# A change to a kernel

A Trainium2 kernel in Tile. Each change is traced through the code before it is run; then its result is given, and at the end why.

## The inputs

From the reference program:

~~~python
D_MODEL = 2048
BATCH = 1
SEQ = 256
DEPTH = 1
N_META = 16
D_MIX = 2 * D_MODEL
D_CONV = D_MIX // 2
CONV_GROUPS = 16
SHORT_CONV_W = 3
D_SSM = D_MIX - D_CONV
SSM_HEAD_DIM = 64
SSM_HEADS = D_SSM // SSM_HEAD_DIM
SSM_GROUPS = 8
SSM_HEADS_PER_GROUP = SSM_HEADS // SSM_GROUPS
SSM_STATE = 128
SSM_CONV_W = 4
CHUNK = 128
SSD_FRONT_PAD = CHUNK - N_META
D_XBC = D_SSM + 2 * SSM_GROUPS * SSM_STATE
D_IN_PROJ = 3 * D_CONV + D_SSM + D_XBC + SSM_HEADS
D_FF = 4 * D_MODEL
EPS = 1e-6
DT_MIN = 1e-3
DT_MAX = 1e-1
kernel_name = "hymba_shortconv_ssd_hybrid_layer"
_first_inputs = setup_inputs
_narrow_inputs = setup_inputs
~~~

The reference program's inputs, by name, type and shape:

~~~text
x: float32 [1, 256, 2048]
meta_tokens: float32 [16, 2048]
w_in: float32 [1, 2048, 12320]
short_conv_w: float32 [1, 3, 2048]
conv_norm_g: float32 [1, 2048]
ssm_conv_w: float32 [1, 4, 4096]
ssm_conv_b: float32 [1, 4096]
dt_bias: float32 [1, 32]
a_log: float32 [1, 32]
d_skip: float32 [1, 32]
ssm_norm_g: float32 [1, 2048]
w_out: float32 [1, 4096, 2048]
pre_mix_g: float32 [1, 2048]
post_mix_g: float32 [1, 2048]
pre_mlp_g: float32 [1, 2048]
post_mlp_g: float32 [1, 2048]
w_ff1: float32 [1, 2048, 8192]
w_ff2: float32 [1, 8192, 2048]
~~~

## The kernel

This version passes the check below.

~~~python
from contextlib import ExitStack
import numpy as np
import concourse.bass as bass
import concourse.tile as tile
from concourse import mybir
from concourse._compat import with_exitstack
F32 = mybir.dt.float32
F32R = mybir.dt.float32r
BF16 = mybir.dt.bfloat16
AF = mybir.ActivationFunctionType
ALU = mybir.AluOpType
AX = mybir.AxisListType
P = 128
D = 2048
SEQ = 256
META = 16
T = SEQ + META
KD = D // P
DFF = 4 * D
NFF = DFF // P
NCONV = 16
NGRP = 8
EPS = 1e-6
O_B, O_C, O_V, O_Z, O_X = 0, 2048, 4096, 6144, 8192
O_SB, O_SC, O_DT = 10240, 11264, 12288
V_G0, V_G2, V_GCN, V_GSN, V_SCW, V_CW, V_CB, V_DSK, V_DTB, V_AL = (
    0, 16, 32, 48, 64, 112, 240, 272, 288, 289)
NV = 290
C_ID, C_MASK, C_REP, C_SEL, C_M4, C_OZ, C_HOT, C_NS = (
    0, 128, 256, 384, 392, 396, 397, 403)
NCST = 787
def bc(ap, axis, shape):
    return ap.unsqueeze(axis).broadcast_to(shape)
@with_exitstack
def hymba_layer(ctx: ExitStack, tc: tile.TileContext, ht, x, meta, vec, cst, g1, g3,
                w_in, w_out, w_ff1, w_ff2, out):
    nc = tc.nc
    PSUM = bass.MemoryType.PSUM
    mm = nc.tensor.matmul
    tr = nc.tensor.transpose
    stt = nc.vector.scalar_tensor_tensor
    ts = nc.vector.tensor_scalar
    mul = nc.vector.tensor_mul
    act = nc.scalar.activation
    const = ctx.enter_context(tc.tile_pool(name="const", bufs=1))
    ring = ctx.enter_context(tc.tile_pool(name="ring", bufs=3))
    yctx = ctx.enter_context(ExitStack())
    nrm = yctx.enter_context(tc.tile_pool(name="nrm", bufs=1, side="right"))
    pm = ctx.enter_context(tc.tile_pool(name="pm", bufs=4, space=PSUM))
    pa = ctx.enter_context(tc.tile_pool(name="pa", bufs=3, space=PSUM))
    pn = ctx.enter_context(tc.tile_pool(name="pn", bufs=1, space=PSUM))
    def banks(i):
        if i % 2 == 0:
            return [pm.tile([P, 512], F32, tag="mm", name="mm") for _ in range(4)]
        return ([pa.tile([P, 512], F32, tag="aux", name="mm") for _ in range(3)]
                + [pn.tile([P, 512], F32, tag="n", name="mm")])
    def auxbank():
        return pa.tile([P, 512], F32, tag="aux", name="aux")
    def rsqrt(r, v, t):
        act(t, v, AF.Sqrt)
        nc.vector.reciprocal(r, t)
        stt(t, r, -0.5, v, op0=ALU.mult, op1=ALU.mult)
        mul(t, t, r)
        stt(r, t, 1.5, r, op0=ALU.add, op1=ALU.mult)
    aux, clock = [], [0]
    def later(delay, fn):
        aux.append((clock[0] + delay, fn))
    def chain(steps):
        if steps:
            (delay, fn), rest = steps[0], steps[1:]
            def run():
                fn()
                chain(rest)
            later(delay, run)
    def pump():
        clock[0] += 1
        due = [a for a in aux if a[0] <= clock[0]]
        if due:
            first = min(due, key=lambda a: a[0])
            aux.remove(first)
            first[1]()
    def drain():
        while aux:
            pump()
    def kp(w, k0, nk, c0, n):
        return w[k0 * P:(k0 + nk) * P, c0:c0 + n].rearrange("(k p) n -> p k n", p=P)
    groups = []
    for q in range(4):
        conv, ssm = [("c", q), ("v", q), ("b", q)], [("s", 2 * q), ("s", 2 * q + 1)]
        groups += [("z", q)] + (conv + ssm if q == 0 else ssm + conv)
    pieces = []
    for kind, i in groups:
        for j in range(4):
            if kind == "s":
                segs = [(0, O_X + 256 * i, 256), (256, O_SB + P * i, P), (384, O_SC + P * i, P)]
            else:
                base = {"z": O_Z, "c": O_C, "v": O_V, "b": O_B}[kind]
                segs = [(0, base + 512 * i, 512)]
            pieces.append((4, [(d, d + n, kp(w_in, 4 * j, 4, c, n)) for d, c, n in segs]))
    k_out = [2 * (8 * half + 2 * q + i) for q in range(4) for half in range(2) for i in range(2)]
    k_ff = list(range(0, NFF, 2))
    base_out = len(pieces)
    pieces += [(2, [(0, 1024, kp(w_out, k, 2, 1024 * h, 1024))]) for h in range(2) for k in k_out]
    base_ff1 = len(pieces)
    pieces += [(4, [(0, 512, kp(w_ff1, 4 * j, 4, 512 * n, 512))]) for n in range(16) for j in range(4)]
    base_ff2 = len(pieces)
    pieces += [(2, [(0, 1024, kp(w_ff2, k, 2, 1024 * h, 1024))]) for h in range(2) for k in k_ff]
    parts = {}
    def fetch(i):
        nk = pieces[i][0]
        got = []
        for t, d, n in (("raw", F32, 3), ("wh", F32R, 3), ("wl", F32R, 2)):
            more = t == "wl" and i >= base_out and i % 3 == 2
            tile_ = (wl3 if more else ring).tile([P, 2048], d, tag=t, name=t, bufs=1 if more else n)
            got.append(tile_.rearrange("p (k n) -> p k n", k=nk))
        return got
    def rows_in(i, raw, ks):
        for lo, hi, src in pieces[i][1]:
            nc.sync.dma_start(raw[:, ks, lo:hi], src[:, ks])
    def halve(raw, wh, wl, ks):
        nc.scalar.copy(wh[:, ks], raw[:, ks])
        nc.vector.tensor_sub(wl[:, ks], raw[:, ks], wh[:, ks])
    def load(i):
        if i >= len(pieces) or i in parts:
            return
        nk = pieces[i][0]
        raw, wh, wl = fetch(i)
        rows_in(i, raw, slice(0, nk))
        step = 1 if base_ff1 < i < base_ff1 + 3 else nk // 2
        for k in range(0, nk, step):
            halve(raw, wh, wl, slice(k, k + step))
        parts[i] = (wh, wl)
    def piece(i):
        for d in range(3):
            load(i + d)
        return parts[i]
    vec_sb = const.tile([P, NV], F32, name="vec_sb")
    cst_sb = const.tile([P, NCST], F32, name="cst_sb")
    ident = cst_sb[:, C_ID:C_ID + P]
    ones = const.tile([P, P], F32, name="ones")
    nc.vector.memset(ones, 1.0)
    nsel = nrm.tile([P, 6, 64], F32R, name="nsel")
    hot = nrm.tile([P, 6, P], F32R, name="hot")
    rhl = nrm.tile([P, SEQ], F32R, name="rhl")
    def vcol(i):
        return vec_sb[:, i:i + 1]
    ybuf = yctx.enter_context(tc.tile_pool(name="ybuf", bufs=1, side="right"))
    yt = [ybuf.tile([P, 2, SEQ], F32, tag=f"y{i}", name=f"y{i}") for i in range(16)]
    def scratch(tag, dtype=F32):
        t = nrm.tile([P, 2, SEQ], dtype, tag=tag, name=tag)
        return t.rearrange("p a b -> p (a b)")
    quarters = {}
    def sumsq(q, y2, rows):
        sq, sqh, sql = scratch("sq"), scratch("sqh", F32R), scratch("sql", F32R)
        act(sq, y2.rearrange("p a b -> p (a b)"), AF.Square)
        nc.scalar.copy(sqh, sq)
        nc.vector.tensor_sub(sql, sq, sqh)
        def products():
            if q not in quarters:
                quarters[q] = [pn.tile([P, 512], F32, tag="n", name="nps"), 0]
            ps, n = quarters[q]
            for t in range(2):
                for s_ in (sqh, sql):
                    mm(ps[:64, :SEQ], lhsT=nsel[:, rows[t]], rhs=s_[:, t * SEQ:(t + 1) * SEQ],
                       start=(n == 0), stop=(n == 15))
                    n += 1
            quarters[q][1] = n
            if n == 16:
                norm_rows(q)
                chain([(8 if i == 0 else 1, lambda i=i: norm_apply(q, i)) for i in range(4)])
        later(5, products)
    def norm_rows(q):
        ps = quarters[q][0]
        v = scratch("nv")[:64, :SEQ]
        rt = scratch("nr")[:64]
        r, t = rt[:, :SEQ], rt[:, SEQ:]
        ts(v, ps[:64, :SEQ], EPS, None, op0=ALU.add)
        rsqrt(r, v, t)
        nc.vector.tensor_copy(rhl[:64], r)
        nc.vector.tensor_sub(rhl[32:64], r[32:64], rhl[32:64])
    def norm_apply(q, i):
        rb = auxbank()
        if i < 2:
            y2, gcol, slots = yt[2 * q + i], V_GCN + 4 * q + 2 * i, (2 * i, 2 * i + 1)
        else:
            y2, gcol, slots = yt[8 + 2 * q + i - 2], V_GSN + 4 * q + 2 * (i - 2), (2 + i,)
        for n, slot in enumerate(slots):
            mm(rb[:, n * SEQ:(n + 1) * SEQ], lhsT=hot[:, slot], rhs=rhl, start=True, stop=True)
        for t in range(2):
            n = t if i < 2 else 0
            stt(y2[:, t], y2[:, t], vcol(gcol + t), rb[:, n * SEQ:(n + 1) * SEQ],
                op0=ALU.mult, op1=ALU.mult)
    with ExitStack() as p1:
        xp = p1.enter_context(tc.tile_pool(name="xp", bufs=1, side="right"))
        sp = p1.enter_context(tc.tile_pool(name="sp", bufs=1))
        XH = [xp.tile([P, T], F32R, name=f"XH{k}") for k in range(KD)]
        XL = [xp.tile([P, T], F32R, name=f"XL{k}") for k in range(KD)]
        R0 = xp.tile([P, T], F32, name="R0")
        R0sq = xp.tile([P, T], F32, name="R0sq")
        dtt = xp.tile([P, 4, 32], F32, name="dtt")
        hlx = xp.tile([P, 2, P], F32, name="hlx")
        ah = xp.tile([P, 2, 4, P], F32R, name="ah")
        idb = xp.tile([P, P], BF16, name="idb")
        mkb = xp.tile([P, 4, P], BF16, name="mkb")
        xs0 = sp.tile([P, 2, T], F32, tag="xs", name="hs0", bufs=2)
        hs = [xs0[:, 0], xs0[:, 1]] + [yt[k].rearrange("p a b -> p (a b)")[:, :T] for k in range(2, KD)]
        wdt = sp.tile([P, 2, 256], F32, tag="xd", name="wdt").rearrange("p a b -> p (a b)")
        warm = xp.tile([P, 1], F32, name="warm")
        act(warm, ones[:, 0:1], AF.Square)
        nc.sync.dma_start(vec_sb, vec)
        nc.gpsimd.dma_start(cst_sb, cst)
        nc.gpsimd.dma_start(wdt.rearrange("p (k n) -> p k n", k=KD), kp(w_in, 0, KD, O_DT, 32))
        rq = xp.tile([P, 3, 3], F32, name="rq")
        def split_input(k):
            if k % 4 == 0:
                first.append(fetch(k // 4))
                parts[k // 4] = first[-1][1:]
            one = slice(k % 4, k % 4 + 1)
            nc.sync.dma_start(hs[k], ht[k * P:(k + 1) * P, :])
            rows_in(k // 4, first[-1][0], one)
            halve(*first[-1], one)
            act(XH[k], hs[k], AF.Copy, scale=vcol(V_G0 + k))
            stt(XL[k], hs[k], vcol(V_G0 + k), XH[k].bitcast(F32), op0=ALU.mult, op1=ALU.subtract)
        first = []
        def norm_input(k):
            xg = sp.tile([P, T], F32, tag="acc", name="xg", bufs=3)
            stt(xg, hs[k], vcol(V_G0 + k), R0, op0=ALU.mult, op1=ALU.mult)
            nc.scalar.copy(XH[k], xg)
            nc.vector.tensor_sub(XL[k], xg, XH[k])
        def input_norms():
            v, r, t = rq[:, 0], rq[:, 1], rq[:, 2]
            nc.vector.memset(v, 0.0)
            for i, (src, n) in enumerate(((meta, META), (x[:P], P), (x[P:], P))):
                xn = ring.tile([P, 2048], F32, tag="raw", name="xn")[:n]
                nc.sync.dma_start(xn, src)
                act(xn, xn, AF.Square, accum_out=v[:n, i:i + 1])
            ts(v, v, 1.0 / D, EPS, op0=ALU.mult, op1=ALU.add)
            rsqrt(r, v, t)
            dg = sp.tile([P, T], F32, tag="th", name="dg", bufs=2)
            ps = auxbank()
            for i, (lo, n) in enumerate(((0, META), (META, P), (META + P, P))):
                ts(dg[:n, lo:lo + n], ident[:n, :n], r[:n, i:i + 1], None, op0=ALU.mult)
                mm(ps[:, lo:lo + n], lhsT=ones[:n], rhs=dg[:n, lo:lo + n], start=True, stop=True)
            nc.scalar.copy(R0, ps[:, :T])
            act(R0sq, R0, AF.Square)
        def small(tag, dtype=F32):
            if tag not in ("e", "d", "sts"):
                return scratch(tag, dtype)
            shape = [P, 2, 256] if tag == "sts" else [P, 4, P]
            t = sp.tile(shape, dtype, tag=tag, name="dt_" + tag, bufs=1 if tag == "sts" else 2)
            return t.rearrange("p a b -> p (a b)")
        dts = {}
        def dt_proj():
            wdh = small("sqh", F32R)
            wdl = small("sql", F32R)
            nc.scalar.copy(wdh, wdt)
            nc.vector.tensor_sub(wdl, wdt, wdh)
            dp = auxbank()
            for k in range(KD):
                ks = slice(32 * k, 32 * (k + 1))
                mm(dp[:32, :T], lhsT=wdh[:, ks], rhs=XH[k], start=(k == 0), stop=False)
                mm(dp[:32, :T], lhsT=wdh[:, ks], rhs=XL[k], start=False, stop=False)
                mm(dp[:32, :T], lhsT=wdl[:, ks], rhs=XH[k], start=False, stop=(k == KD - 1))
            dv = small("sts")[:32, :T]
            mul(dv, dp[:32, :T], R0[:32])
            ts(dv, dv, vec_sb[:32, V_DTB:V_DTB + 1], None, op0=ALU.add)
            dts["dv"] = dv
        def dt_softplus(step):
            if step == 0:
                dts.update(zip(("e", "s", "q", "p", "dt"),
                               (small(n)[:32, :T] for n in ("sq", "nv", "nr", "e", "d"))))
            v, e, s_, q_, p_, dt_ = (dts[n] for n in ("dv", "e", "s", "q", "p", "dt"))
            if step == 0:
                stt(e, v, -1.0, v, op0=ALU.mult, op1=ALU.max)
                act(e, e, AF.Exp, scale=-1.0)
                ts(q_, e, 2.0, None, op0=ALU.add)
                nc.vector.reciprocal(q_, q_)
            elif step == 1:
                mul(s_, e, q_)
                mul(q_, s_, s_)
                ts(p_, q_, 1.0 / 15.0, None, op0=ALU.mult)
            elif step < 5:
                for n in ((13, 11), (9, 7), (5, 3))[step - 2]:
                    stt(p_, p_, 1.0 / n, q_, op0=ALU.add, op1=ALU.mult)
            else:
                stt(p_, p_, 1.0, s_, op0=ALU.add, op1=ALU.mult)
                ts(v, v, 0.0, None, op0=ALU.max)
                stt(dt_, p_, 2.0, v, op0=ALU.mult, op1=ALU.add)
        def dt_decay():
            dt_ = dts["dt"]
            one1 = small("nr")
            ad, acs = small("sq")[:32, :T], small("nv")
            nc.vector.memset(one1, 1.0)
            nc.vector.memset(acs, 0.0)
            an = sp.tile([32, 1], F32, tag="an", name="an")
            act(an, vec_sb[:32, V_AL:V_AL + 1], AF.Exp)
            ts(ad, dt_, an, -1.0, op0=ALU.mult, op1=ALU.mult)
            for a, b in ((0, META), (META, META + P), (META + P, T)):
                nc.vector.tensor_tensor_scan(acs[:32, a:b], one1[:32, :b - a], ad[:, a:b], 0.0,
                                             op0=ALU.mult, op1=ALU.add)
            dd = small("sts")[:32, :META + P]
            for a, b in ((0, META), (META, META + P)):
                act(dd[:, a:b], acs[:32, a:b], AF.Exp, bias=acs[:32, b - 1:b], scale=-1.0)
            mul(dd, dd, dt_[:, :META + P])
            dts.update(acs=acs, dd=dd)
        def dt_flip():
            dt_, dd = dts["dt"], dts["dd"]
            tq = auxbank()
            tr(tq[:, 0:32], dt_[:, META:META + P], ident[:32, :32])
            tr(tq[:, 32:64], dt_[:, META + P:T], ident[:32, :32])
            tr(tq[:, 64:96], dd[:, META:META + P], ident[:32, :32])
            tr(tq[:META, 96:128], dd[:, :META], ident[:32, :32])
            nc.vector.tensor_copy(dtt[:, 0:3].rearrange("p a b -> p (a b)"), tq[:, 0:96])
            nc.vector.tensor_copy(dtt[:META, 3], tq[:META, 96:128])
        def dt_stack():
            acs = dts["acs"]
            rep = auxbank()
            mm(rep[:, :SEQ], lhsT=cst_sb[:, C_REP:C_REP + P], rhs=acs[:, META:T], start=True, stop=True)
            ahi, alo = small("sqh", F32R)[:, :SEQ], small("sq")[:, :SEQ]
            nc.vector.tensor_copy(ahi, rep[:, :SEQ])
            nc.vector.tensor_sub(alo, rep[:, :SEQ], ahi)
            ahf = ahi.bitcast(F32)
            m4 = cst_sb[:, C_M4:C_M4 + 4]
            nc.vector.memset(hlx[0:64], 1.0)
            for c in range(2):
                cs = slice(P * c, P * (c + 1))
                ts(hlx[64:96, c], ahf[64:96, cs], -1.0, None, op0=ALU.mult)
                ts(hlx[96:128, c], alo[96:128, cs], -1.0, None, op0=ALU.mult)
                for lo, hi, src in ((0, 32, ahf), (32, 64, alo)):
                    mul(ah[lo:hi, c], bc(src[lo:hi, cs], 1, [32, 4, P]),
                                         bc(m4[lo:hi], 2, [32, 4, P]))
                for lo, hi in ((64, 96), (96, 128)):
                    nc.vector.tensor_copy(ah[lo:hi, c], bc(m4[lo:hi], 2, [32, 4, P]))
        def dt_consts():
            nc.vector.tensor_copy(idb, ident)
            nc.vector.tensor_copy(mkb, bc(cst_sb[:, C_MASK:C_MASK + P], 1, [P, 4, P]))
            ts(vec_sb[:, V_CW:V_DSK], vec_sb[:, V_CW:V_DSK], 0.5, None, op0=ALU.mult)
            nc.vector.tensor_copy(nsel.rearrange("p i m -> p (i m)"), cst_sb[:, C_NS:C_NS + 384])
            for i in range(6):
                nc.vector.tensor_copy(hot[:, i], cst_sb[:, C_HOT + i:C_HOT + i + 1].broadcast_to([P, P]))
            nc.vector.memset(rhl.bitcast(F32), 0.0)
        pers = p1.enter_context(tc.tile_pool(name="pers", bufs=1))
        xem, bmt = [], []
        for i in range(2):
            a = pers.tile([P, 256], F32, name=f"xem{i}")
            b = pers.tile([P, P], F32, name=f"bmt{i}")
            nc.gpsimd.memset(a, 0.0)
            nc.gpsimd.memset(b, 0.0)
            xem.append(a)
            bmt.append(b)
        def conv4(ps, ft, width, off, dst):
            n = off + width
            raw = sp.tile([P, T], F32, tag="ev", name="ev", bufs=2)
            nc.scalar.copy(raw[:, :n], ps)
            acc = sp.tile([P, T], F32, tag="acc", name="acc", bufs=3)[:, :width]
            th = sp.tile([P, T], F32, tag="th", name="th", bufs=2)[:, :width]
            act(acc, raw[:, off:n], AF.Identity, scale=vcol(V_CW + 96 + ft), bias=vcol(V_CB + ft))
            for k in (2, 1, 0):
                s = 3 - k
                a0 = max(0, s - off)
                stt(acc[:, a0:], raw[:, off - s + a0:n - s], vcol(V_CW + 32 * k + ft), acc[:, a0:],
                    op0=ALU.mult, op1=ALU.add)
            act(th, acc, AF.Tanh)
            stt(dst, th, 1.0, acc, op0=ALU.add, op1=ALU.mult)
        sz = {}
        def silu2(dst, z):
            th = sp.tile([P, T], F32, tag="th", name="th", bufs=2)
            act(th[:, :SEQ], z, AF.Tanh, scale=0.5)
            stt(dst, th[:, :SEQ], 1.0, z, op0=ALU.add, op1=ALU.mult)
        def first_gate(g, t):
            mul(sz[g][:, t], sz[g][:, t], R0[:, META:])
            silu2(sz[g][:, t], sz[g][:, t])
        def heads(ap):
            return ap.rearrange("p (h d) -> p h d", h=4)
        def ssd(g, xs, bf, cf):
            xe, bm = xem[g % 2], bmt[g % 2]
            sel = cst_sb[:, C_SEL + g:C_SEL + g + 1]
            xd = sp.tile([P, 2, 256], F32, tag="xd", name="xd")
            xe1 = sp.tile([P, 256], F32, tag="xe1", name="xe1")
            b1 = sp.tile([P, P], F32, tag="b1", name="b1")
            cb = sp.tile([P, 2, P], F32, tag="cb", name="cb")
            sts = sp.tile([P, 2, 256], F32, tag="sts", name="sts")
            es, ds = [], []
            got = {}
            def dts_of(i, n):
                return bc(dtt[:n, i, 4 * g:4 * g + 4], 2, [n, 4, 64])
            def flip_x():
                t1 = auxbank()
                for c in range(2):
                    for t in range(2):
                        tr(t1[:, (2 * c + t) * P:(2 * c + t + 1) * P],
                           xs[:, t, META + P * c:META + P * (c + 1)], ident)
                for c in range(2):
                    mul(heads(xd[:, c]), heads(t1[:, c * 256:(c + 1) * 256]), dts_of(c, P))
                mul(heads(xe1), heads(t1[:, 0:256]), dts_of(2, P))
            def flip_b():
                t2 = auxbank()
                for t in range(2):
                    tr(t2[:META, t * P:(t + 1) * P], xs[:, t, :META], ident)
                tr(t2[:META, 256:384], bf[:, :META], ident)
                tr(t2[:, 384:512], bf[:, META:META + P], ident)
                mul(heads(xe[:META]), heads(t2[:META, 0:256]), dts_of(3, META))
                nc.scalar.copy(bm[:META], t2[:META, 256:384])
                nc.scalar.copy(b1, t2[:, 384:512])
            def c_times_b():
                cbp = auxbank()
                for c in range(2):
                    mm(cbp[:, c * P:(c + 1) * P], lhsT=bf[:, META + P * c:META + P * (c + 1)],
                       rhs=cf[:, P * c:P * (c + 1)], start=True, stop=True)
                nc.scalar.copy(cb.rearrange("p a b -> p (a b)"), cbp[:, :256])
                lz = sp.tile([P, P], F32R, tag="lz", name="lz")
                ts(lz, cst_sb[:, C_OZ:C_OZ + 1].broadcast_to([P, P]), sel, None, op0=ALU.mult)
                got["lz"] = lz
            def states():
                s_ = auxbank()
                mm(s_[:, 0:256], lhsT=bm, rhs=xe, start=True, stop=True)
                mm(s_[:, 256:512], lhsT=b1, rhs=xe1, start=True, stop=True)
                nc.scalar.copy(sts[:, 0], s_[:, 0:256])
                mul(heads(sts[:, 1]), heads(sts[:, 0]), got["last"].unsqueeze(2).broadcast_to([P, 4, 64]))
                nc.vector.tensor_add(sts[:, 1], sts[:, 1], s_[:, 256:512])
            def from_start(c):
                def run():
                    pe = auxbank()
                    mm(pe, lhsT=got["lz"], rhs=ah[:, c].rearrange("p r l -> p (r l)"), start=True, stop=True)
                    e = sp.tile([P, 4, P], F32, tag="e", name="e", bufs=2)
                    act(e.rearrange("p r l -> p (r l)"), pe, AF.Exp)
                    es.append(e)
                    lg = sp.tile([P, P], F32R, tag="lg", name="lg", bufs=2)
                    ts(lg, hlx[:, c], sel, None, op0=ALU.mult)
                    got["lg"] = lg
                    if c == 0:
                        got["last"] = sp.tile([P, 4], F32, tag="last", name="last")
                        nc.scalar.copy(got["last"], e[:, :, P - 1])
                    mul(e, e, bc(cf[:, P * c:P * (c + 1)], 1, [P, 4, P]))
                return run
            def within(c):
                def run():
                    pd = auxbank()
                    mm(pd, lhsT=idb, rhs=mkb.rearrange("p r l -> p (r l)"), start=True, stop=False)
                    mm(pd, lhsT=got["lg"], rhs=ah[:, c].rearrange("p r l -> p (r l)"), start=False, stop=True)
                    d_ = sp.tile([P, 4, P], F32, tag="d", name="d_", bufs=2)
                    act(d_.rearrange("p r l -> p (r l)"), pd, AF.Exp)
                    ds.append(d_)
                    mul(d_, d_, bc(cb[:, c], 1, [P, 4, P]))
                return run
            def outputs(c):
                def run():
                    if c == 0:
                        got["y"] = auxbank()
                    yp = got["y"]
                    for t in range(2):
                        cols = slice(t * 256 + c * P, t * 256 + (c + 1) * P)
                        for first in (True, False):
                            for j in range(2):
                                r = 2 * t + j
                                hsl = slice(r * 64, (r + 1) * 64)
                                mm(yp[64 * j:64 * (j + 1), cols],
                                   lhsT=xd[:, c, hsl] if first else sts[:, c, hsl],
                                   rhs=ds[c][:, r] if first else es[c][:, r],
                                   start=first, stop=not first)
                return run
            def gate():
                y2 = yt[8 + g]
                for t in range(2):
                    stt(y2[:, t], xs[:, t, META:], vcol(V_DSK + 2 * g + t),
                        got["y"][:, t * SEQ:(t + 1) * SEQ], op0=ALU.mult, op1=ALU.add)
                stt(y2, sz.pop(g), 0.5, y2, op0=ALU.mult, op1=ALU.mult)
            def norm():
                sumsq(g // 2, yt[8 + g], (4 + g % 2, 4 + g % 2))
            chain([(5, flip_x), (1, flip_b), (1, c_times_b), (1, from_start(0)), (1, within(0)),
                   (1, states), (1, from_start(1)), (1, within(1)), (2, outputs(0)), (1, outputs(1)),
                   (1, gate), (1, norm)])
        def product(o, wh, wl, k, f, kk, lo):
            fs = slice(f * P, (f + 1) * P)
            mm(o, lhsT=wh[:, k, fs], rhs=XH[kk][:, lo:], start=(kk == 0), stop=False)
            mm(o, lhsT=wh[:, k, fs], rhs=XL[kk][:, lo:], start=False, stop=False)
            mm(o, lhsT=wl[:, k, fs], rhs=XH[kk][:, lo:], start=False, stop=(kk == KD - 1))
        t_lo = {"z": META, "b": META, "c": META - 2, "v": META - 2}
        for gi, (kind, idx) in enumerate(groups):
            raw_x = gi < 4
            ps = banks(0)
            if kind == "s":
                xs = sp.tile([P, 2, T], F32, tag="xs", name="xs", bufs=2)
                bf = sp.tile([P, T], F32, tag="bf", name="bf", bufs=2)
                cf = sp.tile([P, SEQ], F32, tag="cf", name="cf", bufs=2)
            elif kind == "z":
                for g in (2 * idx, 2 * idx + 1):
                    sz[g] = sp.tile([P, 2, SEQ], F32, tag="sz", name="sz", bufs=2)
            elif kind == "c":
                cs_t = sp.tile([P, 4, SEQ + 2], F32, tag="cs", name="cs_t")
            for j in range(4):
                if gi == 0:
                    for k in range(4 * (j + (j > 0)), min(4 * j + 8, KD)):
                        split_input(k)
                if gi > 0 or j == 3:
                    for d in range(3):
                        load(4 * gi + j + d)
                if gi == 1 and j == 1:
                    input_norms()
                wh, wl = parts[4 * gi + j]
                if gi == 4:
                    for k in range(4 * j, 4 * j + 4):
                        norm_input(k)
                if gi == 0:
                    for k in range(4):
                        for f in range(4):
                            product(ps[f][:, :SEQ], wh, wl, k, f, 4 * j + k, META)
                for f in range(4):
                    if kind == "s":
                        lo = 0 if f < 3 else META - 4
                    else:
                        lo = t_lo[kind]
                    o = ps[f][:, :T - lo]
                    for k in range(4 if gi else 0):
                        product(o, wh, wl, k, f, 4 * j + k, lo)
                    if j < 3:
                        pump()
                        continue
                    if kind == "s":
                        if f < 2:
                            conv4(o, 2 * idx + f, T, 0, xs[:, f])
                        elif f == 2:
                            conv4(o, 16 + idx, T, 0, bf)
                        else:
                            conv4(o, 24 + idx, SEQ, 4, cf)
                    elif kind == "z":
                        z = sz[2 * idx + f // 2][:, f % 2]
                        if raw_x:
                            nc.scalar.copy(z, o)
                        else:
                            silu2(z, o)
                    elif kind == "c":
                        nc.scalar.copy(cs_t[:, f], o)
                        if raw_x:
                            mul(cs_t[:, f], cs_t[:, f], R0sq[:, META - 2:])
                    elif kind == "v":
                        ft = 4 * idx + f
                        q = sp.tile([P, T], F32, tag="ev", name="q", bufs=2)[:, :SEQ + 2]
                        mul(q, cs_t[:, f], o)
                        yy = yt[2 * idx + f // 2][:, f % 2]
                        act(yy, q[:, 2:], AF.Copy, scale=vcol(V_SCW + 32 + ft))
                        stt(yy, q[:, 1:SEQ + 1], vcol(V_SCW + 16 + ft), yy, op0=ALU.mult, op1=ALU.add)
                        stt(yy, q[:, 0:SEQ], vcol(V_SCW + ft), yy, op0=ALU.mult, op1=ALU.add)
                    else:
                        yy = yt[2 * idx + f // 2][:, f % 2]
                        mul(yy, yy, o)
                        if raw_x:
                            mul(yy, yy, R0[:, META:])
                        if f % 2:
                            later(1, lambda q=idx, i=f // 2: sumsq(q, yt[2 * q + i], (2 * i, 2 * i + 1)))
                    pump()
            if gi == 1:
                steps = [(1, lambda g=g, t=t: first_gate(g, t)) for g in range(2) for t in range(2)]
                steps += [(1, dt_proj)] + [(2 if i < 2 else 1, lambda i=i: dt_softplus(i)) for i in range(6)]
                chain(steps + [(1, dt_decay), (6, dt_stack), (1, dt_flip), (1, dt_consts)])
            if kind == "s":
                ssd(idx, xs, bf, cf)
    jit = ctx.enter_context(tc.tile_pool(name="jit", bufs=3))
    wl3 = ctx.enter_context(tc.tile_pool(name="wl3", bufs=1))
    left = ctx.enter_context(tc.tile_pool(name="left", bufs=1))
    def tok_stationary(base, korder, src, parity, dst, gain, ssq, done):
        npc = len(korder)
        split = {}
        def prep(i):
            if i <= 2 * npc:
                load(base + i)
            if i >= 2 * npc or i in split:
                return
            yh = jit.tile([P, 2, SEQ], F32R, tag="jh", name="jh")
            yl = jit.tile([P, 2, SEQ], F32R, tag="jl", name="jl")
            s = src[korder[i % npc] // 2]
            nc.scalar.copy(yh, s)
            nc.vector.tensor_sub(yl, s, yh)
            split[i] = (yh, yl)
        for h in range(2):
            four = banks(parity + h)
            ps = [four[:2], four[2:]]
            for step in [[i] for i in range(npc - 2)] + [[npc - 2, npc - 1]]:
                for i in step:
                    for d in range(3):
                        prep(npc * h + i + d)
                for blk in range(2):
                    bs = slice(blk * P, (blk + 1) * P)
                    for nb in range(2):
                        ns = slice(512 * nb, 512 * (nb + 1))
                        o = ps[blk][nb]
                        for i in step:
                            wh, wl = parts[base + npc * h + i]
                            yh, yl = split[npc * h + i]
                            for k in range(2):
                                first = i == 0 and k == 0
                                last = i == npc - 1 and k == 1
                                mm(o, lhsT=yh[:, k, bs], rhs=wh[:, k, ns], start=first, stop=False)
                                mm(o, lhsT=yh[:, k, bs], rhs=wl[:, k, ns], start=False, stop=False)
                                mm(o, lhsT=yl[:, k, bs], rhs=wh[:, k, ns], start=False, stop=last)
                        pump()
                        if step[-1] == npc - 1:
                            ns = slice(1024 * h + 512 * nb, 1024 * h + 512 * (nb + 1))
                            square_sum(o, ssq[:, blk, 2 * h + nb:2 * h + nb + 1])
                            if h == 1 and nb == 1:
                                mean_square(ssq[:, blk])
                            mul(dst[:, blk, ns], o, gain[:, ns])
                    if h == 1 and step[-1] == npc - 1:
                        done(blk)
    def square_sum(ap, total):
        junk = left.tile([P, 512], F32, tag="junk", name="junk")
        act(junk, ap, AF.Square, accum_out=total)
    def mean_square(sums):
        nc.vector.reduce_sum(rv[:, 0:1], sums, axis=AX.X)
        ts(rv[:, 0:1], rv[:, 0:1], 1.0 / D, EPS, op0=ALU.mult, op1=ALU.add)
    def rstd(dst):
        rsqrt(dst, rv[:, 0:1], rv[:, 1:2])
    hres = left.tile([P, 2, D], F32, name="hres")
    ssq = left.tile([P, 3, 2, 4], F32, name="ssq")
    rr = left.tile([P, 3, 2], F32, name="rr")
    rv = left.tile([P, 2], F32, name="rv")
    R2 = left.tile([P, SEQ], F32, name="R2")
    dg2 = left.tile([P, 2, P], F32, name="dg2")
    xpool = ExitStack()
    xr = xpool.enter_context(tc.tile_pool(name="xr", bufs=1))
    xt = [xr.tile([P, D], F32, name="xt0")]
    gt = xr.tile([P, D], F32, name="g1t")
    xt.append(xr.tile([P, D], F32, name="xt1"))
    nc.scalar.dma_start(gt, g1.partition_broadcast(P).rearrange("p a b -> p (a b)"))
    for blk in range(2):
        nc.scalar.dma_start(xt[blk], x[blk * P:(blk + 1) * P, :])
    def residual(blk):
        r = rr[:, 0, blk:blk + 1]
        rstd(r)
        for nb in range(4):
            ns = slice(512 * nb, 512 * (nb + 1))
            stt(hres[:, blk, ns], hres[:, blk, ns], r, xt[blk][:, ns], op0=ALU.mult, op1=ALU.add)
    tok_stationary(base_out, k_out, yt, 0, hres, gt, ssq[:, 0], residual)
    drain()
    xpool.close()
    yctx.close()
    h2pool = ExitStack()
    h2p = h2pool.enter_context(tc.tile_pool(name="h2p", bufs=1, reuse_waits="tile"))
    hbp = ctx.enter_context(tc.tile_pool(name="hbp", bufs=1, side="right"))
    hb = [hbp.tile([P, 2, SEQ], F32, tag=f"h{i}", name=f"h{i}") for i in range(NFF // 2)]
    H2 = {k: [h2p.tile([P, SEQ], F32R, tag=f"h2{a}{k}", name=f"h2{a}{k}") for a in "hl"]
          for k in list(range(4, KD)) + list(range(4))}
    for blk in range(2):
        bs = slice(blk * P, (blk + 1) * P)
        for k4 in range(4):
            tp = pm.tile([P, 512], F32, tag="mm", name="tp")
            for k in range(4):
                tr(tp[:, k * P:(k + 1) * P], hres[:, blk, (4 * k4 + k) * P:(4 * k4 + k + 1) * P], ident)
            flat = jit.tile([P, 4, P], F32, tag="jh", name="flat")
            nc.scalar.copy(flat.rearrange("p k t -> p (k t)"), tp)
            for k in range(4):
                hi, lo = H2[4 * k4 + k]
                g = vcol(V_G2 + 4 * k4 + k)
                end_act = act(hi[:, bs], flat[:, k], AF.Copy, scale=g)
                end_dve = stt(lo[:, bs], flat[:, k], g, hi[:, bs].bitcast(F32), op0=ALU.mult, op1=ALU.subtract)
            if k4 == 0:
                first_dve, first_act = end_dve, end_act
    def second_norm():
        for blk in range(2):
            for nb in range(4):
                square_sum(hres[:, blk, 512 * nb:512 * (nb + 1)], ssq[:, 1, blk, nb:nb + 1])
            mean_square(ssq[:, 1, blk])
            rstd(rr[:, 1, blk:blk + 1])
            ts(dg2[:, blk], ident, rr[:, 1, blk:blk + 1], None, op0=ALU.mult)
        def spread():
            r2p = pm.tile([P, 512], F32, tag="mm", name="r2p")
            for blk in range(2):
                mm(r2p[:, blk * P:(blk + 1) * P], lhsT=ones, rhs=dg2[:, blk], start=True, stop=True)
            nc.scalar.copy(R2, r2p[:, :SEQ])
        later(3, spread)
    tpool = h2pool.enter_context(tc.tile_pool(name="tpool", bufs=2))
    for n in range(16):
        ps = banks(n + 1)
        for j in range(4):
            if n == 0 and j == 0:
                with tc.issue_after(first_dve.ins), tc.issue_after(first_act.ins):
                    piece(base_ff1)
            wh, wl = piece(base_ff1 + 4 * n + j)
            for f in range(4):
                fs = slice(f * P, (f + 1) * P)
                o = ps[f][:, :SEQ]
                for k in range(4):
                    kk = 4 * j + k
                    hh, hl = H2[kk]
                    mm(o, lhsT=wh[:, k, fs], rhs=hh, start=(kk == 0), stop=False)
                    mm(o, lhsT=wh[:, k, fs], rhs=hl, start=False, stop=False)
                    mm(o, lhsT=wl[:, k, fs], rhs=hh, start=False, stop=(kk == KD - 1))
                pump()
                if j == 3:
                    ft = 4 * n + f
                    t_ = tpool.tile([P, SEQ], F32, tag="t", name="t_")
                    stt(t_, o, 0.0, R2, op0=ALU.max, op1=ALU.mult)
                    act(hb[ft // 2][:, ft % 2], t_, AF.Square)
            if n == 0 and j == 1:
                with tc.issue_after(end_act.ins):
                    second_norm()
    h2pool.close()
    fr = ctx.enter_context(tc.tile_pool(name="fr", bufs=1))
    fg = fr.tile([P, 2, D], F32, name="fg")
    g3t = fr.tile([P, D], F32, name="g3t")
    nc.scalar.dma_start(g3t, g3.partition_broadcast(P).rearrange("p a b -> p (a b)"))
    def result(blk):
        r = rr[:, 2, blk:blk + 1]
        rstd(r)
        for nb in range(4):
            ns = slice(512 * nb, 512 * (nb + 1))
            stt(fg[:, blk, ns], fg[:, blk, ns], r, hres[:, blk, ns], op0=ALU.mult, op1=ALU.add)
            nc.sync.dma_start(out[blk * P:(blk + 1) * P, ns], fg[:, blk, ns])
    tok_stationary(base_ff2, k_ff, hb, 1, fg, g3t, ssq[:, 2], result)
def _constants():
    c = np.zeros((P, NCST), np.float32)
    p = np.arange(P)
    c[p, C_ID + p] = 1.0
    c[:, C_MASK:C_MASK + P] = np.where(p[None, :] >= p[:, None], 0.0, -1e30)
    c[p % 32, C_REP + p] = 1.0
    for g in range(NGRP):
        c[:, C_SEL + g] = (p % 32) // 4 == g
    for r in range(4):
        c[:, C_M4 + r] = (p % 32) % 4 == r
    c[:, C_OZ] = p < 64
    for i in range(6):
        c[:, C_HOT + i] = (p % 32 == i) & (p < 64)
        for m in (i, 32 + i):
            c[:, C_NS + 64 * i + m] = 1.0 / 128 if i < 4 else 1.0 / 256
    return c
def kernel(**inputs):
    import concourse.bacc as bacc
    from concourse.bass_utils import run_bass_kernel_spmd
    a = {k: np.asarray(v) for k, v in inputs.items()}
    def cols(v):
        return np.asarray(v).reshape(-1, P).T
    vec = np.concatenate([
        cols(a["pre_mix_g"][0]), cols(a["pre_mlp_g"][0]), cols(a["conv_norm_g"][0]),
        cols(a["ssm_norm_g"][0]),
        *[cols(a["short_conv_w"][0, k]) for k in range(3)],
        *[cols(a["ssm_conv_w"][0, k]) for k in range(4)],
        cols(a["ssm_conv_b"][0]),
        cols(np.repeat(a["d_skip"][0], 64)),
        np.tile(a["dt_bias"][0], 4)[:, None], np.tile(a["a_log"][0], 4)[:, None],
    ], axis=1)
    arrays = {
        "ht": np.ascontiguousarray(np.concatenate([a["meta_tokens"], a["x"][0]], axis=0).T),
        "x": np.ascontiguousarray(a["x"][0]),
        "meta": np.ascontiguousarray(a["meta_tokens"]),
        "vec": np.ascontiguousarray(vec),
        "cst": _constants(),
        "g1": np.ascontiguousarray(a["post_mix_g"]),
        "g3": np.ascontiguousarray(a["post_mlp_g"]),
        "w_in": np.ascontiguousarray(a["w_in"][0]),
        "w_out": np.ascontiguousarray(a["w_out"][0]),
        "w_ff1": np.ascontiguousarray(a["w_ff1"][0]),
        "w_ff2": np.ascontiguousarray(a["w_ff2"][0]),
    }
    nc = bacc.Bacc("TRN2", target_bir_lowering=False, num_devices=1)
    args = [nc.dram_tensor(n, v.shape, F32, kind="ExternalInput").ap() for n, v in arrays.items()]
    args.append(nc.dram_tensor("out", (SEQ, D), F32, kind="ExternalOutput").ap())
    with tile.TileContext(nc) as tc:
        hymba_layer(tc, *args)
    r = run_bass_kernel_spmd(nc, [arrays], core_ids=[0])
    return r.results[0]["out"].reshape(1, SEQ, D)
~~~

## The check

Each version is built for the chip and then run in the instruction-level simulator with its race detector on. The run must end, and the outputs must be finite and agree with the reference within bounds. A version can fail by a data race, a semaphore race, a deadlock, NaN or inf, wrong values, a read of memory that it has not written, or a refusal by the build. The simulator fills memory that was never written with NaN and refuses most reads of bytes that still belong to an earlier tile. Tile gives a tile its slot at its first write; tiles of one tag take their slots in the order in which the code first writes them, while other ready work may be reordered; a deadlock over slots is found when the kernel is built. The race detector takes semaphore waits and drains, with what follows from them, as order. Queue order serves between TensorE's matmuls and transposes, except in the row-tile case below; on another engine it does not order a compute instruction's write after an earlier compute instruction's read, whatever the distance. It also counts as data races, when nothing orders them, two engines on one PSUM bank and 32-partition quadrant, reads included; two matmuls from different row tiles of one tiling mode into one bank and quadrant; and two Pool instructions in which different Q7 cores both read or both write the same 16 partitions, the cores being counted from each operand's start partition. A wait on an engine's compute instruction covers its earlier compute instructions. Most reads of SBUF or PSUM bytes last written under another tensor's name are refused, padding included.

## Change 1, to the kernel above

~~~diff
--- before.py
+++ after.py
@@ -23,16 +23,16 @@
 EPS = 1e-6
 O_B, O_C, O_V, O_Z, O_X = 0, 2048, 4096, 6144, 8192
 O_SB, O_SC, O_DT = 10240, 11264, 12288
-V_G0, V_G2, V_GCN, V_GSN, V_SCW, V_CW, V_CB, V_DSK, V_DTB, V_AL = (
-    0, 16, 32, 48, 64, 112, 240, 272, 288, 289)
-NV = 290
+V_G0, V_GCN, V_GSN, V_SCW, V_CW, V_CB, V_DSK, V_DTB, V_AL = (
+    0, 16, 32, 48, 96, 224, 256, 272, 273)
+NV = 274
 C_ID, C_MASK, C_REP, C_SEL, C_M4, C_OZ, C_HOT, C_NS = (
     0, 128, 256, 384, 392, 396, 397, 403)
 NCST = 787
 def bc(ap, axis, shape):
     return ap.unsqueeze(axis).broadcast_to(shape)
 @with_exitstack
-def hymba_layer(ctx: ExitStack, tc: tile.TileContext, ht, x, meta, vec, cst, g1, g3,
+def hymba_layer(ctx: ExitStack, tc: tile.TileContext, ht, x, meta, vec, cst, g1, g2, g3,
                 w_in, w_out, w_ff1, w_ff2, out):
     nc = tc.nc
     PSUM = bass.MemoryType.PSUM
@@ -110,8 +110,13 @@
         nk = pieces[i][0]
         got = []
         for t, d, n in (("raw", F32, 3), ("wh", F32R, 3), ("wl", F32R, 2)):
-            more = t == "wl" and i >= base_out and i % 3 == 2
-            tile_ = (wl3 if more else ring).tile([P, 2048], d, tag=t, name=t, bufs=1 if more else n)
+            if i == base_ff1 - 1 and t != "raw":
+                pool, n = last, 1
+            elif t == "wl" and i >= base_out and i % 3 == 2:
+                pool, n = wl3, 1
+            else:
+                pool = ring
+            tile_ = pool.tile([P, 2048], d, tag=t, name=t, bufs=n)
             got.append(tile_.rearrange("p (k n) -> p k n", k=nk))
         return got
     def rows_in(i, raw, ks):
@@ -558,7 +563,7 @@
     jit = ctx.enter_context(tc.tile_pool(name="jit", bufs=3))
     wl3 = ctx.enter_context(tc.tile_pool(name="wl3", bufs=1))
     left = ctx.enter_context(tc.tile_pool(name="left", bufs=1))
-    def tok_stationary(base, korder, src, parity, dst, gain, ssq, done):
+    def tok_stationary(base, korder, src, parity, dst, gain, ssq, tail, done, between):
         npc = len(korder)
         split = {}
         def prep(i):
@@ -572,36 +577,45 @@
             nc.scalar.copy(yh, s)
             nc.vector.tensor_sub(yl, s, yh)
             split[i] = (yh, yl)
+        def products(o, h, i, blk, nb):
+            ns, bs = slice(512 * nb, 512 * (nb + 1)), slice(blk * P, (blk + 1) * P)
+            wh, wl = parts[base + npc * h + i]
+            yh, yl = split[npc * h + i]
+            for k in range(2):
+                first, last = i == 0 and k == 0, i == npc - 1 and k == 1
+                mm(o, lhsT=yh[:, k, bs], rhs=wh[:, k, ns], start=first, stop=False)
+                mm(o, lhsT=yh[:, k, bs], rhs=wl[:, k, ns], start=False, stop=False)
+                mm(o, lhsT=yl[:, k, bs], rhs=wh[:, k, ns], start=False, stop=last)
+        def leave(o, h, blk, nb):
+            ns = slice(1024 * h + 512 * nb, 1024 * h + 512 * (nb + 1))
+            square_sum(o, ssq[:, blk, 2 * h + nb:2 * h + nb + 1])
+            if h == 1 and nb == 1:
+                mean_square(ssq[:, blk])
+            mul(dst[:, blk, ns], o, gain[:, ns])
         for h in range(2):
             four = banks(parity + h)
             ps = [four[:2], four[2:]]
-            for step in [[i] for i in range(npc - 2)] + [[npc - 2, npc - 1]]:
-                for i in step:
-                    for d in range(3):
-                        prep(npc * h + i + d)
+            n = npc - tail if h == 1 else npc - 1
+            for i in range(n):
+                for d in range(3):
+                    prep(npc * h + i + d)
                 for blk in range(2):
-                    bs = slice(blk * P, (blk + 1) * P)
                     for nb in range(2):
-                        ns = slice(512 * nb, 512 * (nb + 1))
-                        o = ps[blk][nb]
-                        for i in step:
-                            wh, wl = parts[base + npc * h + i]
-                            yh, yl = split[npc * h + i]
-                            for k in range(2):
-                                first = i == 0 and k == 0
-                                last = i == npc - 1 and k == 1
-                                mm(o, lhsT=yh[:, k, bs], rhs=wh[:, k, ns], start=first, stop=False)
-                                mm(o, lhsT=yh[:, k, bs], rhs=wl[:, k, ns], start=False, stop=False)
-                                mm(o, lhsT=yl[:, k, bs], rhs=wh[:, k, ns], start=False, stop=last)
+                        products(ps[blk][nb], h, i, blk, nb)
                         pump()
-                        if step[-1] == npc - 1:
-                            ns = slice(1024 * h + 512 * nb, 1024 * h + 512 * (nb + 1))
-                            square_sum(o, ssq[:, blk, 2 * h + nb:2 * h + nb + 1])
-                            if h == 1 and nb == 1:
-                                mean_square(ssq[:, blk])
-                            mul(dst[:, blk, ns], o, gain[:, ns])
-                    if h == 1 and step[-1] == npc - 1:
-                        done(blk)
+            for i in range(n, npc + (h == 0)):
+                prep(npc * h + i)
+            prep(npc * (h + 1))
+            for blk in range(2):
+                for nb in range(2):
+                    for i in range(n, npc):
+                        products(ps[blk][nb], h, i, blk, nb)
+                        pump()
+                        if h == 1:
+                            between(blk, nb, i - n)
+                    leave(ps[blk][nb], h, blk, nb)
+                if h == 1:
+                    done(blk)
     def square_sum(ap, total):
         junk = left.tile([P, 512], F32, tag="junk", name="junk")
         act(junk, ap, AF.Square, accum_out=total)
@@ -618,42 +632,55 @@
     dg2 = left.tile([P, 2, P], F32, name="dg2")
     xpool = ExitStack()
     xr = xpool.enter_context(tc.tile_pool(name="xr", bufs=1))
-    xt = [xr.tile([P, D], F32, name="xt0")]
-    gt = xr.tile([P, D], F32, name="g1t")
-    xt.append(xr.tile([P, D], F32, name="xt1"))
-    nc.scalar.dma_start(gt, g1.partition_broadcast(P).rearrange("p a b -> p (a b)"))
+    xt = [xr.tile([P, D], F32, name=f"xt{blk}") for blk in range(2)]
+    last = xpool.enter_context(tc.tile_pool(name="last", bufs=1))
+    gains = xpool.enter_context(tc.tile_pool(name="gains", bufs=1))
+    g1t = gains.tile([P, D], F32, name="g1t")
+    g2t = gains.tile([P, D], F32, name="g2t")
+    for t, src in ((g1t, g1), (g2t, g2)):
+        nc.scalar.dma_start(t, src.partition_broadcast(P).rearrange("p a b -> p (a b)"))
     for blk in range(2):
         nc.scalar.dma_start(xt[blk], x[blk * P:(blk + 1) * P, :])
+    flips = {}
     def residual(blk):
         r = rr[:, 0, blk:blk + 1]
         rstd(r)
-        for nb in range(4):
-            ns = slice(512 * nb, 512 * (nb + 1))
+        for c in range(4):
+            ns = slice(512 * c, 512 * (c + 1))
             stt(hres[:, blk, ns], hres[:, blk, ns], r, xt[blk][:, ns], op0=ALU.mult, op1=ALU.add)
-    tok_stationary(base_out, k_out, yt, 0, hres, gt, ssq[:, 0], residual)
+            mul(xt[blk][:, ns], hres[:, blk, ns], g2t[:, ns])
+    def flip(blk, c):
+        tp = flips[blk][c]
+        for k in range(4):
+            tr(tp[:, k * P:(k + 1) * P], xt[blk][:, (4 * c + k) * P:(4 * c + k + 1) * P], ident)
+    def between(blk, nb, i):
+        if blk == 1 and nb == 1 and i < 2:
+            if not flips:
+                flips[0] = banks(0)
+            flip(0, i)
+    tok_stationary(base_out, k_out, yt, 0, hres, g1t, ssq[:, 0], 3, residual, between)
     drain()
+    flip(0, 2)
+    flip(0, 3)
+    flips[1] = banks(1)
     xpool.close()
     yctx.close()
     h2pool = ExitStack()
     h2p = h2pool.enter_context(tc.tile_pool(name="h2p", bufs=1, reuse_waits="tile"))
     hbp = ctx.enter_context(tc.tile_pool(name="hbp", bufs=1, side="right"))
     hb = [hbp.tile([P, 2, SEQ], F32, tag=f"h{i}", name=f"h{i}") for i in range(NFF // 2)]
-    H2 = {k: [h2p.tile([P, SEQ], F32R, tag=f"h2{a}{k}", name=f"h2{a}{k}") for a in "hl"]
-          for k in list(range(4, KD)) + list(range(4))}
+    H2 = {c: [h2p.tile([P, 4, SEQ], F32R, tag=f"h2{a}{c}", name=f"h2{a}{c}") for a in "hl"]
+          for c in (2, 3, 0, 1)}
     for blk in range(2):
         bs = slice(blk * P, (blk + 1) * P)
-        for k4 in range(4):
-            tp = pm.tile([P, 512], F32, tag="mm", name="tp")
-            for k in range(4):
-                tr(tp[:, k * P:(k + 1) * P], hres[:, blk, (4 * k4 + k) * P:(4 * k4 + k + 1) * P], ident)
-            flat = jit.tile([P, 4, P], F32, tag="jh", name="flat")
-            nc.scalar.copy(flat.rearrange("p k t -> p (k t)"), tp)
-            for k in range(4):
-                hi, lo = H2[4 * k4 + k]
-                g = vcol(V_G2 + 4 * k4 + k)
-                end_act = act(hi[:, bs], flat[:, k], AF.Copy, scale=g)
-                end_dve = stt(lo[:, bs], flat[:, k], g, hi[:, bs].bitcast(F32), op0=ALU.mult, op1=ALU.subtract)
-            if k4 == 0:
+        for c in range(4):
+            if blk == 1:
+                flip(1, c)
+            tp = flips[blk][c].rearrange("p (k t) -> p k t", k=4)
+            hi, lo = H2[c]
+            end_act = nc.scalar.copy(hi[:, :, bs], tp)
+            end_dve = nc.vector.tensor_sub(lo[:, :, bs], tp, hi[:, :, bs])
+            if c == 0:
                 first_dve, first_act = end_dve, end_act
     def second_norm():
         for blk in range(2):
@@ -663,14 +690,14 @@
             rstd(rr[:, 1, blk:blk + 1])
             ts(dg2[:, blk], ident, rr[:, 1, blk:blk + 1], None, op0=ALU.mult)
         def spread():
-            r2p = pm.tile([P, 512], F32, tag="mm", name="r2p")
+            r2p = auxbank()
             for blk in range(2):
                 mm(r2p[:, blk * P:(blk + 1) * P], lhsT=ones, rhs=dg2[:, blk], start=True, stop=True)
             nc.scalar.copy(R2, r2p[:, :SEQ])
         later(3, spread)
     tpool = h2pool.enter_context(tc.tile_pool(name="tpool", bufs=2))
     for n in range(16):
-        ps = banks(n + 1)
+        ps = banks(n)
         for j in range(4):
             if n == 0 and j == 0:
                 with tc.issue_after(first_dve.ins), tc.issue_after(first_act.ins):
@@ -681,7 +708,7 @@
                 o = ps[f][:, :SEQ]
                 for k in range(4):
                     kk = 4 * j + k
-                    hh, hl = H2[kk]
+                    hh, hl = (t[:, k] for t in H2[j])
                     mm(o, lhsT=wh[:, k, fs], rhs=hh, start=(kk == 0), stop=False)
                     mm(o, lhsT=wh[:, k, fs], rhs=hl, start=False, stop=False)
                     mm(o, lhsT=wl[:, k, fs], rhs=hh, start=False, stop=(kk == KD - 1))
@@ -706,7 +733,7 @@
             ns = slice(512 * nb, 512 * (nb + 1))
             stt(fg[:, blk, ns], fg[:, blk, ns], r, hres[:, blk, ns], op0=ALU.mult, op1=ALU.add)
             nc.sync.dma_start(out[blk * P:(blk + 1) * P, ns], fg[:, blk, ns])
-    tok_stationary(base_ff2, k_ff, hb, 1, fg, g3t, ssq[:, 2], result)
+    tok_stationary(base_ff2, k_ff, hb, 0, fg, g3t, ssq[:, 2], 2, result, lambda *a: None)
 def _constants():
     c = np.zeros((P, NCST), np.float32)
     p = np.arange(P)
@@ -730,7 +757,7 @@
     def cols(v):
         return np.asarray(v).reshape(-1, P).T
     vec = np.concatenate([
-        cols(a["pre_mix_g"][0]), cols(a["pre_mlp_g"][0]), cols(a["conv_norm_g"][0]),
+        cols(a["pre_mix_g"][0]), cols(a["conv_norm_g"][0]),
         cols(a["ssm_norm_g"][0]),
         *[cols(a["short_conv_w"][0, k]) for k in range(3)],
         *[cols(a["ssm_conv_w"][0, k]) for k in range(4)],
@@ -745,6 +772,7 @@
         "vec": np.ascontiguousarray(vec),
         "cst": _constants(),
         "g1": np.ascontiguousarray(a["post_mix_g"]),
+        "g2": np.ascontiguousarray(a["pre_mlp_g"]),
         "g3": np.ascontiguousarray(a["post_mlp_g"]),
         "w_in": np.ascontiguousarray(a["w_in"][0]),
         "w_out": np.ascontiguousarray(a["w_out"][0]),
~~~

### Trace

1. Hunks in order.
- `V_*` drops `V_G2`; `NV` = 274.
- The signature gains `g2`.
- `fetch` puts `wh` and `wl` of piece `base_ff1 - 1` into pool `last`.
- `tok_stationary` takes `tail` and `between`, with new `products` and `leave`.
- `xpool` now holds `xr` (xt0, xt1), `last` and `gains` (g1t, g2t).
- `residual` overwrites `xt[blk]` with `hres*g2`; `flip` transposes it into `flips` banks.
- `H2` becomes 4+4 tiles [P, 4, SEQ], made in order 2, 3, 0, 1.
- `r2p` moves to `auxbank()`; ff1 uses `banks(n)`; ff2 uses parity 0.
- The host drops pre_mlp_g from `vec` and adds array `g2`.

2. Column offsets: G0 0-15, GCN 16-31, GSN 32-47, SCW 48-95, CW 96-223, CB 224-255, DSK 256-271, DTB 272, AL 273. The concatenation gives the same widths in the same order. `V_CW:V_DSK` still covers CW and CB. No use of `V_G2` is left. The dictionary order ht, x, meta, vec, cst, g1, g2, g3 matches the signature. Closed.

3. Is `last` bound before `fetch` needs it? 24 groups of 4 pieces give `base_out` = 96 and `base_ff1` = 128. The projection loop loads up to 97. Piece 127 is loaded in the second half of w_out, after `last = xpool.enter_context(...)`. The `first, last` inside `products` are local. Closed.

4. Tail of w_out, h=1: n = 16-3 = 13. Trip i=0 preps 16, 17, 18; trip i=12 preps 28, 29, 30; the tail then preps 29, 30, 31 and 32. `jh` and `jl` need 29, 30, 31 live: three slots, enough. `wh`: 125 and 126 in the ring, 127 in `last`, 128 takes the third ring slot once 124 is done. `wl`: 125 % 3 = 2 is in `wl3`, 126 in the ring, 127 in `last`, 128 % 3 = 2 wants `wl3` again.

5. Does the `wl3` reuse lock? The `tensor_sub` writing wl of 128 stands before the tail products that read wl of 125. It waits until 125 is released, after the product at blk 1, nb 1. Those products need weights 125 to 127, `split` and the four banks already held, none of which depends on 128. `leave` and `residual(0)` are ready DVE work that may pass the waiting subtraction. No cycle. The old h=0 step [14, 15] was similar: it called prep(17) before the products of 14, four pieces over three slots. So a release counts readers that the code writes later than the next tile's write. Closed.

6. h=0: n = 15, trips 0 to 14, then piece 15; `prep(16)` repeats harmlessly. Each bank gets `start` at i=0, k=0 and `stop` at i=15, k=1. ff2: npc=32, tail 2, h=1 n=30; trip 29 preps 61 to 63. `prep(64)` calls `load(base + 64)`, which is `len(pieces)` and returns. Before `prep(12)` in h=0 there are 40 pumps as before, so `norm_apply` still precedes its splits. Closed.

7. Banks. w_out h=0 uses pm, h=1 uses pa and pn. `flips[0] = banks(0)` comes at blk 1, nb 1, i-n = 0, after h=0's pm tiles were read out by `leave`. `flips[1] = banks(1)` follows h=1's readers. ff1 n=0 takes pm after `flips[0]`; `r2p` takes a pa slot after `flips[1]`, at n=0, j=2; n=1 takes pa and pn. n=15 is odd (pa and pn), so ff2 h=0 on pm alternates. R2 is made before the stt of n=0, j=3. First writes per tag are in this order. No slot cycle appears.

8. Values. `done(0)` runs before any blk 1 product, so `flip(0, 0)` and `flip(0, 1)` read an `xt[0]` already holding `hres*g2`. `flip(0, 2)` and `flip(0, 3)` follow `drain()`. In `residual` the stt reads xt before `mul` overwrites the same slice, and Tile orders it. `hi` is the rounded product and `lo` the remainder, as before. `H2[j]` with `t[:, k]` is row block 4j+k. Correct.

9. Legality. `nc.scalar.copy(hi[:, :, bs], tp)` is [P, 4, 128] from one bank. `tensor_sub(lo, tp, hi)` has one PSUM input; the Trainium skill's PSUM page allows VectorE only one. The subtraction reads `hi`, so ACT and DVE accesses to that bank are ordered by data. Transposes are fp32 from SBUF with `ident`, each into its own 128 columns. Each clears the bank's bits, but nothing accumulates there.

10. Space in w_out. const 1120+3168+512 = 4800; ring 65536; jit 12288; wl3 8192; left 20640; left side 111456. xpool: xt 16384 + last 16384 + gains 16384 = 49152. Right: nrm 15872 + ybuf 32768 = 48640. Sum 209248, under about 212,800. ff1 totals 111456 + 32768 + 2048 + 65536 = 211808, unchanged and accepted before, so the smaller sum fits.

11. After `xpool.close()` the loop still runs `flip(1, c)`, reading `xt[1]` of the closed pool. From 111456: xt0 ends at 119648, xt1 at 127840, `last` at 144224. In h2p, H2[2] lies on xt0, H2[3] on xt1, H2[0] and H2[1] on `last`. In the code, the blk 0, c=3 copy into H2[3] stands before `flip(1, 0)`. Can it overwrite xt1 first?

12. A Tile release depends on all accessors of the tile and is generated after tracing; step 5 showed late readers counted in a ring. On that rule H2[3]'s first write waits for the release of xt1, hence for `flip(1, 0..3)`. Those need `residual(1)` and the pa and pn banks, freed by `leave`; none needs H2. No cycle. If instead closing a pool fixed the accessors, xt1 would be read after being overwritten, or refused. The printed lines do not show a read after a close elsewhere: `drain()` and the placement of `nrm` in `yctx` avoid it. This stays an open risk.

13. `issue_after(first_dve.ins)` now names blk 1, c=0, as the old code also named blk 1. Pieces 129 and 130 wait behind it; it needs only `flip(1, 0)`. hb tiles overlap g1t and g2t, whose last readers are in w_out's tail. Closed.

14. Weighing: indices, banks, slots, space and values all close. The riskiest access is `flip(1, c)` reading `xt[1]` after `xpool.close()`, with H2[3] on its bytes. It is closed by the release rule that counts every accessor, as in the old step `[npc - 2, npc - 1]`. The forecast is a pass, with a stale or refused read as the main alternative.

Verdict before the run: it passes the check (chance of passing: 64 in 100).

### Result

The version passed the check.

## Why change 1 passed

A near version deadlocked:

~~~text
DeadlockException: Deadlock detected!
Tile r2p_9025 (needed by I-9026, InstMatmult from kernel.py::695) is waiting for a slot of tag 'mm' of pool 'pm' (bufs=4); all of that tag's slots are held by mm_8817, mm_8818, mm_8819, mm_8820.
Tile wh_9410 (needed by I-9413, InstTensorCopy from kernel.py::126) is waiting for a slot of tag 'wh' (without tag= or offset=, a tile's tag is its name) of pool 'ring' (bufs=3); all of that tag's slots are held by wh_9226, wh_9282, wh_9354.
[cut]
~~~

From that version to this one:

~~~diff
--- before.py
+++ after.py
@@ -691,5 +691,5 @@
             ts(dg2[:, blk], ident, rr[:, 1, blk:blk + 1], None, op0=ALU.mult)
         def spread():
-            r2p = pm.tile([P, 512], F32, tag="mm", name="r2p")
+            r2p = auxbank()
             for blk in range(2):
                 mm(r2p[:, blk * P:(blk + 1) * P], lhsT=ones, rhs=dg2[:, blk], start=True, stop=True)
~~~

The easiest place to break was the PSUM slot for `r2p`. ff1 now opens with `ps = banks(n)`, so at n=0 the four accumulators hold all four slots of tag "mm" in `pm`. They are released only after `stt(t_, o, 0.0, R2, ...)` at j=3. That instruction needs `R2`, which `spread` copies from `r2p`, traced during j=2.

The near version took `r2p` from `pm`. Its message says exactly this: `r2p_9025` waits for tag 'mm', held by `mm_8817` to `mm_8820`. Those banks wait for R2, and R2 waits for a bank. The `wh` line is likely a consequence: the ring's pieces are not released because ff1 cannot advance.

Here `r2p = auxbank()` draws from `pa`. Its three slots were last taken by `flips[1] = banks(1)`, and they free after the blk 1 copies and subtractions into `H2`, which need no R2. The next user is n=1, after R2 exists.

The kernel before the change had `r2p` in `pm` too, but `banks(n + 1)` put the n=0 accumulators in `pa` and `pn`, so that choice protected it.

The rule, from the message and the Tile slot behaviour given with the check: a tile cannot wait for a slot whose holders need that tile's result. Tile finds this at build, so nothing of the near version reached a chip.

The trace in hindsight. The forecast was right. Step 7 decided it: it puts `r2p` in `pa`, after `flips[1]` and before n=1, and it says that n=0 takes `pm`, though it never states that those accumulators hold all four slots until R2 exists.
Step 8, "`done(0)` runs before any blk 1 product": false; 13 trips (i=0 to 12) of h=1 already make blk 1 products. It precedes only the tail's.
Step 10, "unchanged": false; with the step's own padding `vec_sb` falls from 1184 to 1120 bytes, so the earlier sum was 211872, not 211808.
Step 13, "it needs only `flip(1, 0)`": false; the subtraction also reads `hi`, written by the ScalarE copy.
Step 12 rested on a guess about closed pools. The pass settles that `flip(1, c)` after `xpool.close()` is accepted and ordered in this version.

To carry over. When a change swaps which PSUM pool holds a loop's accumulators, check every helper tile made inside the loop: if accumulators that already hold their slots when it is first written need its result for their release, it must come from a tag they do not fill.
